# A change to a kernel

A Trainium2 kernel in Tile for eight cores. Each change is traced through the code before it is run; then its result is given, and at the end why.

## The reference

~~~python
import jax, jax.numpy as jnp
from jax import lax
import numpy as np
D_MODEL = 2048
BATCH = 1
SEQ = 256
DEPTH = 1
HEAD_DIM = 128
N_ATTN_HEADS = 8
ATTN_WIDTH = N_ATTN_HEADS * HEAD_DIM
CONV_CHANNELS = D_MODEL - ATTN_WIDTH
CONV_GROUPS = 8
MIX_WIDTH = ATTN_WIDTH + CONV_CHANNELS
IN_COLS = 3 * ATTN_WIDTH + 2 * CONV_CHANNELS
MOBA_BLOCK = 256
MOBA_TOPK = 3
Q_CHUNK = 64
CONV_WIDTH = 31
D_FF = 4 * D_MODEL
RMS_EPS = 1e-6
LN_EPS = 1e-5
kernel_name = 'hybrid_moba_conformer_layer'
def rms_norm(x, g):
    xf = x.astype(jnp.float32)
    y = xf * lax.rsqrt(jnp.mean(xf * xf, axis=-1, keepdims=True) + RMS_EPS)
    return (y * g.astype(jnp.float32)).astype(x.dtype)
def layer_norm(x, g, b):
    xf = x.astype(jnp.float32)
    mu = jnp.mean(xf, axis=-1, keepdims=True)
    var = jnp.mean(jnp.square(xf - mu), axis=-1, keepdims=True)
    y = (xf - mu) * lax.rsqrt(var + LN_EPS)
    return (y * g.astype(jnp.float32) + b.astype(jnp.float32)).astype(x.dtype)
def alibi_slopes(n_heads):
    return jnp.asarray(2.0 ** (-8.0 * np.arange(1, n_heads + 1) / n_heads), dtype=jnp.float32)
def moba_attention(q, k, v):
    B, H, S, Dh = q.shape
    L = MOBA_BLOCK
    n_blocks = -(-S // L)
    pad = n_blocks * L - S
    kp = jnp.pad(k, ((0, 0), (0, 0), (0, pad), (0, 0)))
    vp = jnp.pad(v, ((0, 0), (0, 0), (0, pad), (0, 0)))
    k_blk = kp.reshape(B, H, n_blocks, L, Dh)
    v_blk = vp.reshape(B, H, n_blocks, L, Dh)
    k_mean = jnp.mean(k_blk.astype(jnp.float32), axis=3)
    topk = min(MOBA_TOPK, n_blocks)
    scale = Dh ** -0.5
    slopes = alibi_slopes(H)
    n_chunks = S // Q_CHUNK
    q_chunks = q.reshape(B, H, n_chunks, Q_CHUNK, Dh).transpose(2, 0, 1, 3, 4)
    gather = jax.vmap(jax.vmap(lambda blocks, idx: blocks[idx]))
    neg_inf = -jnp.inf
    def chunk_fn(args):
        c, qc = args
        q0 = c * Q_CHUNK
        blk = q0 // L
        q_pos = q0 + jnp.arange(Q_CHUNK)
        gate = jnp.einsum('bhqd,bhnd->bhqn', qc.astype(jnp.float32), k_mean)
        gate = jnp.where(jnp.arange(n_blocks) < blk, gate, neg_inf)
        _, sel = lax.top_k(gate, topk)
        sel_valid = jnp.arange(topk) < blk
        k_sel = gather(k_blk, sel)
        v_sel = gather(v_blk, sel)
        s_sel = jnp.einsum('bhqd,bhqrld->bhqrl', qc, k_sel,
                           preferred_element_type=jnp.float32) * scale
        k_pos_sel = sel[..., None] * L + jnp.arange(L)
        dist_sel = jnp.abs(q_pos[None, None, :, None, None] - k_pos_sel).astype(jnp.float32)
        s_sel = jnp.where(sel_valid[:, None],
                          s_sel - slopes[None, :, None, None, None] * dist_sel, neg_inf)
        k_own = lax.dynamic_slice_in_dim(kp, blk * L, L, axis=2)
        v_own = lax.dynamic_slice_in_dim(vp, blk * L, L, axis=2)
        s_own = jnp.einsum('bhqd,bhld->bhql', qc, k_own,
                           preferred_element_type=jnp.float32) * scale
        k_pos_own = blk * L + jnp.arange(L)
        dist_own = jnp.abs(q_pos[:, None] - k_pos_own[None, :]).astype(jnp.float32)
        causal = k_pos_own[None, :] <= q_pos[:, None]
        s_own = jnp.where(causal, s_own - slopes[:, None, None] * dist_own, neg_inf)
        s = jnp.concatenate([s_sel.reshape(B, H, Q_CHUNK, topk * L), s_own], axis=-1)
        p = jax.nn.softmax(s, axis=-1)
        p_sel = p[..., :topk * L].reshape(B, H, Q_CHUNK, topk, L).astype(v.dtype)
        p_own = p[..., topk * L:].astype(v.dtype)
        out = (jnp.einsum('bhqrl,bhqrld->bhqd', p_sel, v_sel, preferred_element_type=jnp.float32)
               + jnp.einsum('bhql,bhld->bhqd', p_own, v_own, preferred_element_type=jnp.float32))
        return out.astype(qc.dtype)
    out = lax.map(chunk_fn, (jnp.arange(n_chunks), q_chunks))
    return out.transpose(1, 0, 3, 2, 4).reshape(B, S, H * Dh)
def conformer_conv(u, b_glu, w_dw, b_dw, ln_g, ln_b):
    u = u + b_glu
    val, gt = jnp.split(u, 2, axis=-1)
    h = val * jax.nn.sigmoid(gt)
    C = h.shape[-1]
    rhs = w_dw.reshape(CONV_WIDTH, 1, C)
    y = lax.conv_general_dilated(h, rhs, window_strides=(1,),
                                 padding=[(CONV_WIDTH - 1, 0)],
                                 dimension_numbers=('NWC', 'WIO', 'NWC'),
                                 feature_group_count=C)
    y = layer_norm(y + b_dw, ln_g, ln_b)
    return jax.nn.silu(y)
def setup_float32(seed: int = 0) -> dict:
    key = jax.random.key(0)
    ks = jax.random.split(key, 14)
    f32 = jnp.float32
    def nrm(k, shape, scale):
        return jax.random.normal(k, shape, f32) * scale
    def gain(k, shape):
        return 1.0 + 0.02 * jax.random.normal(k, shape, f32)
    return {
        'x': nrm(ks[0], (BATCH, SEQ, D_MODEL), 1.0),
        'g_mix_pre': gain(ks[1], (DEPTH, D_MODEL)),
        'w_in': nrm(ks[2], (DEPTH, D_MODEL, IN_COLS), D_MODEL ** -0.5),
        'b_glu': nrm(ks[3], (DEPTH, 2 * CONV_CHANNELS), 0.02),
        'w_dw': nrm(ks[4], (DEPTH, CONV_WIDTH, CONV_CHANNELS), CONV_WIDTH ** -0.5),
        'b_dw': nrm(ks[5], (DEPTH, CONV_CHANNELS), 0.02),
        'ln_conv_g': gain(ks[6], (DEPTH, CONV_CHANNELS)),
        'ln_conv_b': nrm(ks[7], (DEPTH, CONV_CHANNELS), 0.02),
        'w_out': nrm(ks[8], (DEPTH, MIX_WIDTH, D_MODEL), MIX_WIDTH ** -0.5),
        'g_mix_post': gain(ks[9], (DEPTH, D_MODEL)),
        'g_ffn_pre': gain(ks[10], (DEPTH, D_MODEL)),
        'w_ff1': nrm(ks[11], (DEPTH, D_MODEL, D_FF), D_MODEL ** -0.5),
        'w_ff2': nrm(ks[12], (DEPTH, D_FF, D_MODEL), D_FF ** -0.5),
        'g_ffn_post': gain(ks[13], (DEPTH, D_MODEL)),
    }
def reference_float32(x, g_mix_pre, w_in, b_glu, w_dw, b_dw, ln_conv_g, ln_conv_b, w_out,
              g_mix_post, g_ffn_pre, w_ff1, w_ff2, g_ffn_post):
    B, S, _ = x.shape
    h = x
    for l in range(DEPTH):
        a = rms_norm(h, g_mix_pre[l])
        proj = a @ w_in[l]
        q = proj[..., :ATTN_WIDTH]
        k = proj[..., ATTN_WIDTH:2 * ATTN_WIDTH]
        v = proj[..., 2 * ATTN_WIDTH:3 * ATTN_WIDTH]
        u = proj[..., 3 * ATTN_WIDTH:]
        to_heads = lambda t: t.reshape(B, S, N_ATTN_HEADS, HEAD_DIM).transpose(0, 2, 1, 3)
        attn = moba_attention(to_heads(q), to_heads(k), to_heads(v))
        conv = conformer_conv(u, b_glu[l], w_dw[l], b_dw[l], ln_conv_g[l], ln_conv_b[l])
        mixed = jnp.concatenate([attn, conv], axis=-1) @ w_out[l]
        h = h + rms_norm(mixed, g_mix_post[l])
        f = rms_norm(h, g_ffn_pre[l])
        f = jnp.square(jax.nn.relu(f @ w_ff1[l])) @ w_ff2[l]
        h = h + rms_norm(f, g_ffn_post[l])
    return h
_drawn_inputs = setup_float32
def setup_float32(seed=0):
    import zlib
    import numpy as np
    out = dict(_drawn_inputs(seed))
    spreads = {}
    factors = {'g_mix_pre': 3.007,
     'b_glu': 3.7,
     'ln_conv_g': 12.554,
     'ln_conv_b': 13.633,
     'g_mix_post': 3.733,
     'g_ffn_pre': 13.565,
     'g_ffn_post': 17.232,
     'b_dw': 5.899}
    for name, (base, spread) in spreads.items():
        noise = np.random.default_rng([zlib.crc32(name.encode()), seed]).standard_normal(out[name].shape)
        drawn = base * np.exp(spread * noise) if base else spread * noise
        out[name] = __import__('jax').numpy.asarray(drawn.astype(out[name].dtype))
    for name, factor in factors.items():
        out[name] = (out[name] * factor).astype(out[name].dtype)
    return out
def setup_inputs():
    return {k: jnp.asarray(v).astype(jnp.bfloat16) for k, v in setup_float32(0).items()}
def reference(**inputs):
    out = reference_float32(**{k: v.astype(jnp.float32) for k, v in inputs.items()})
    return jax.tree.map(lambda v: v.astype(jnp.bfloat16), out)
~~~

## The kernel

This version passes the check below.

~~~python
import concourse.tile as tile
import concourse.bass as bass
from concourse import mybir
from concourse.libnrt import PhysicalAddress, logical_to_physical_core_id
import numpy as np
G = [list(range(8))]
ALL = ("core_a", "core_b", "hbm")
F32 = mybir.dt.float32
BF = mybir.dt.bfloat16
AF = mybir.ActivationFunctionType
OP = mybir.AluOpType
AX = mybir.AxisListType
ET = mybir.EngineType
RMS_EPS = 1e-6
LN_EPS = 1e-5
QSCALE = 128.0 ** -0.5
def input_shard_spec():
    return {
        "x": (None, None, "hbm"),
        "g_mix_pre": (None, "hbm"),
        "w_dw": (None, None, ALL),
        "b_dw": (None, ALL),
        "ln_conv_g": (None, ALL),
        "ln_conv_b": (None, ALL),
        "w_ff1": (None, None, ALL),
        "w_ff2": (None, ALL, None),
    }
def peers(arm):
    base = arm.logical - arm.logical % 8
    return [PhysicalAddress.from_phys(logical_to_physical_core_id(base + r, arm.node_id_4), node_id=arm.node_id_4)
            for r in range(8)]
def kernel(tc, ins, outs):
    nc = tc.nc
    V, A, P, T = nc.vector, nc.scalar, nc.gpsimd, nc.tensor
    out = outs[0]
    def after(inst, dep):
        tc.add_manual_dep(
            inst.ins, dep.ins.name,
            mybir.DependencyInfo(mybir.DependencyClass.Sync, mybir.DependencyReason.DATA),
            reason="load order")
        return inst
    slopes = nc.inline_tensor(
        np.repeat((2.0 ** -np.arange(1.0, 9.0))[:, None], 128, 1).astype(np.float32), name="slopes")
    with tc.sbuf_pool(name="sb", bufs=1) as sb, \
         tc.psum_pool(name="acc", bufs=4) as pacc, \
         tc.psum_pool(name="tr", bufs=1) as ptr, \
         tc.psum_pool(name="sm", bufs=2) as psm, \
         tc.psum_pool(name="wm", bufs=1) as pwm, \
         tc.manual_schedule(engines={ET.PE, ET.DVE, ET.Activation, ET.Pool, ET.SP}):
        def t_(shape, dt, name):
            return sb.tile(list(shape), dt, name=name)
        def acc():
            return pacc.tile([128, 512], F32, name="acc")
        def small():
            return psm.tile([128, 512], F32, name="sm")
        def ttr():
            return ptr.tile([128, 1024], BF, name="pt")
        xh = t_([128, 2, 1024], BF, "xh")
        xv = ins["x"][0].rearrange("(i p) d -> p i d", p=128)
        veca = t_([39, 128], BF, "veca")
        vecb = t_([5, 128], BF, "vecb")
        for c in range(2):
            nc.scalar.dma_start(out=xh[:, :, 512 * c:512 * c + 512], in_=xv[:, :, 512 * c:512 * c + 512])
        pid = nc.sync.partition_id()
        par, pair = pid % 2, pid // 2
        win = t_([128, 5, 8, 256], BF, "win")
        wv = ins["w_in"][0].rearrange("(k p) c -> p k c", p=128)
        SEG = {"val": 3, "gate": 4, "k": 1, "q": 0, "v": 2}
        def load_win(s, hf):
            return nc.sync.dma_start(out=win[:, SEG[s], 4 * hf:4 * hf + 4, :],
                                     in_=wv[:, bass.ds(par * 8 + 4 * hf, 4), bass.ds(pair * 256 + SEG[s] * 1024, 256)])
        load_win("val", 0)
        load_win("val", 1)
        load_win("gate", 0)
        nc.scalar.dma_start(out=veca[0:8, :], in_=ins["g_mix_pre"][0].rearrange("(k p) -> k p", p=128))
        nc.scalar.dma_start(out=veca[8:39, :], in_=ins["w_dw"][0])
        A.preload_act_table_set("natural_log_exp_and_others")
        slope = t_([128, 1], F32, "slope")
        vpar = V.partition_id() % 2
        identf = t_([128, 128], F32, "identf")
        ident = t_([128, 128], BF, "ident")
        P.memset(identf[:], 0.0)
        P.affine_select(out=identf[:], in_=identf[:], pattern=[[-1, 128]], compare_op=OP.not_equal,
                        fill=1.0, base=0, channel_multiplier=1)
        P.tensor_copy(ident[:], identf[:])
        onesf = t_([128, 128], F32, "onesf")
        P.memset(onesf[:], 1.0)
        ones_mean = t_([8, 128], F32, "ones_mean")
        P.memset(ones_mean[:], 1.0 / 1024)
        onesb = t_([128, 1], BF, "onesb")
        P.memset(onesb[:], 1.0)
        eps_r = t_([128, 1], F32, "eps_r")
        P.memset(eps_r[:], RMS_EPS)
        eps_l = t_([128, 1], F32, "eps_l")
        P.memset(eps_l[:], LN_EPS)
        hp = [t_([128, 158], BF, f"hp{i}") for i in range(2)]
        P.memset(hp[0][:, 0:30], 0.0)
        dist = t_([128, 256], F32, "dist")
        sel = t_([128, 144], BF, "sel")
        perm = t_([128, 128], BF, "perm")
        sel8 = t_([8, 16, 8], BF, "sel8")
        selr = t_([128, 16], F32, "selr")
        msum = t_([128, 16, 8], F32, "msum")
        def consts2():
            P.iota(dist[:], pattern=[[1, 256]], base=-128, channel_multiplier=-1, allow_small_or_imprecise_dtypes=True)
            P.affine_select(out=dist[:], in_=dist[:], pattern=[[-1, 256]], compare_op=OP.is_ge,
                            fill=-1e30, base=128, channel_multiplier=1)
            P.memset(sel[:], 0.0)
        def consts3():
            identf_ct = identf[:].rearrange("p (r t) -> p t r", t=16)
            V.tensor_reduce(out=selr[:], in_=identf_ct, axis=AX.X, op=OP.add)
            V.tensor_copy(sel[:, 7:135].rearrange("p (t c) -> p t c", c=8)[:, :, 0], selr[:])
            V.tensor_reduce(out=selr[:], in_=identf[:].rearrange("p (t c) -> p t c", c=8), axis=AX.X, op=OP.add)
            V.tensor_scalar(out=msum[:], in0=selr[:].unsqueeze(2).broadcast_to([128, 16, 8]), scalar1=1.0 / 2048,
                            scalar2=None, op0=OP.mult)
            V.tensor_copy(perm[:].rearrange("p (t c) -> p c t", c=8), ident[:].rearrange("p (c t) -> p c t", t=16))
            V.tensor_copy(sel8[:], ident[0:8, 0:8].unsqueeze(1).broadcast_to([8, 16, 8]))
        ssr = t_([128, 4], F32, "ssr")
        rvg = [t_([128, 256], BF, f"rvg{i}") for i in range(2)]
        rkq = [t_([128, 256], BF, f"rkq{i}") for i in range(2)]
        rv = [t_([128, 128], BF, f"rv{i}") for i in range(2)]
        stg = [t_([8, 256], F32, f"stg{i}") for i in range(2)]
        rb = [t_([128, 4, 512], BF, f"rb{i}") for i in range(2)]
        rf = rb
        hT = [[t_([128, 8, 128], BF, f"hT{i}{j}") for j in range(2)] for i in range(2)]
        w1 = t_([128, 2, 2, 8, 512], BF, "w1")
        fin = [w1[:, 0, i].rearrange("p c n -> p (c n)")[:, 0:2048].rearrange("p (r n) -> p r n", r=8) for i in range(2)]
        xo2 = t_([128, 2, 256], BF, "xo")
        shared = [ssr] + rvg + rkq + rv + stg + rb + hT[0] + hT[1] + [w1, xo2]
        with tc.collective(replica_groups=G, shared_outs=[s[:] for s in shared], sems=24) as cc:
            sems = list(cc.sems)
            def send(dst, src, **kw):
                s = sems.pop(0)
                inc = cc.remote_dma_broadcast_einops(dst, src, remote_sem=s, **kw)
                return cc.wait_inc(s, inc, acquire=[dst])
            class Group:
                def __init__(self, *dsts):
                    self.sem, self.inc, self.dsts = sems.pop(0), 0, dsts
                def send(self, dst, src, **kw):
                    self.inc += cc.remote_dma_broadcast_einops(dst, src, remote_sem=self.sem, **kw)
                def wait(self):
                    cc.wait_inc(self.sem, self.inc, acquire=list(self.dsts))
            def pair_send(items):
                use = [sems.pop(0) for _ in items]
                for arm in tc.SwitchCoreId([ET.Pool], n=128):
                    ps = peers(arm)
                    r = arm.logical % 8
                    q = ps[r ^ 1]
                    assert q.die_id == ps[r].die_id
                    for (dst, src), s in zip(items, use):
                        cc.remote_dma_fused([bass.RemoteDMATransfer(
                            dma_engine_mask=0xffff, src=src(r % 2),
                            dst=bass.Dst(dst, rid=q.rid, pnc=q.pnc, write_sem=s.sem))])
                for (dst, src), s in zip(items, use):
                    cc.wait_inc(s, 16, acquire=[dst])
            warm = t_([128, 512], BF, "warm")
            V.memset(warm[:], 0.0)
            pw = pwm.tile([128, 512], F32, name="wm")
            def keep_warm(n):
                for _ in range(n):
                    T.matmul(pw[:], lhsT=warm[:, 0:128], rhs=warm[:], start=True, stop=True)
            keep_warm(5)
            pv = small()
            T.matmul(pv[:, 0:39], lhsT=veca[:], rhs=ident[0:39, 0:39], start=True, stop=True)
            vt = t_([128, 39], F32, "vt")
            V.tensor_copy(vt[:], pv[:, 0:39])
            vb = t_([128, 5], F32, "vb")
            bval, bgate = vb[:, 3:4], vb[:, 4:5]
            bdw, lng, lnb = vb[:, 0:1], vb[:, 1:2], vb[:, 2:3]
            def vec_b():
                p = small()
                T.matmul(p[:, 0:5], lhsT=vecb[:], rhs=ident[0:5, 0:5], start=True, stop=True)
                V.tensor_copy(vb[:], p[:, 0:5])
            xT = t_([128, 8, 256], BF, "xT")
            ssq = t_([128, 2, 2], F32, "ssq")
            sqj = t_([128, 512], BF, "sqj")
            wd = t_([128, 31, 128], BF, "wd")
            taps = list(range(31))
            def build_wd(eng, n):
                for t in [taps.pop(0) for _ in range(n)]:
                    if eng is A:
                        A.activation(out=wd[:, t, :], in_=ident[:], func=AF.Copy, scale=vt[:, 8 + t:9 + t])
                    else:
                        eng.tensor_scalar(out=wd[:, t, :], in0=ident[:], scalar1=vt[:, 8 + t:9 + t], scalar2=None, op0=OP.mult)
            for g in range(2):
                pt = ttr() if g == 0 else psm.tile([128, 1024], BF, name="sm")
                for kk in range(4):
                    k = 4 * g + kk
                    for i in range(2):
                        T.transpose(pt[:, 256 * kk + 128 * i:256 * kk + 128 * i + 128], xh[:, i, 128 * k:128 * k + 128], ident[:])
                for i in range(2):
                    sq_last = A.activation(out=sqj[:], in_=xh[:, i, 512 * g:512 * g + 512], func=AF.Square, accum_out=ssq[:, g, i:i + 1])
                for kk in range(4):
                    k = 4 * g + kk
                    if k >= 6:
                        A.activation(out=xT[:, k, :], in_=pt[:, 256 * kk:256 * kk + 256], func=AF.Copy, scale=vt[:, k:k + 1])
                    else:
                        V.tensor_scalar(out=xT[:, k, :], in0=pt[:, 256 * kk:256 * kk + 256], scalar1=vt[:, k:k + 1],
                                        scalar2=None, op0=OP.mult)
            ssq2 = ssq[:].rearrange("p g i -> p (g i)")
            svg = [t_([128, 2, 2, 128], BF, f"svg{i}") for i in range(2)]
            skq = [t_([128, 2, 2, 128], BF, f"skq{i}") for i in range(2)]
            sv = [t_([128, 2, 128], BF, f"sv{i}") for i in range(2)]
            pvg = [None, None]
            pkq = [None, None]
            pvv = [None, None]
            def proj(p, seg, i, k0, k1):
                for b in range(2):
                    for k in range(k0, k1):
                        T.matmul(p[:, 256 * i + 128 * b:256 * i + 128 * b + 128],
                                 lhsT=win[:, SEG[seg], k, 128 * b:128 * b + 128], rhs=xT[:, k, 128 * i:128 * i + 128],
                                 start=(i == 0 and b == 0 and k == 0), stop=(k == 7), skip_group_check=True)
            def proj_v(i):
                p = pvv[i] = acc()
                for k in range(8):
                    T.matmul(p[:, 0:256], lhsT=xT[:, k, 128 * i:128 * i + 128], rhs=win[:, SEG["v"], k, :],
                             start=(k == 0), stop=(k == 7))
            rsb = t_([128, 256], F32, "rsb")
            rs = t_([128, 2], F32, "rs")
            lnr = t_([128, 2], F32, "lnr")
            diag = t_([128, 2, 128], F32, "diag")
            def rbc(i, n):
                return rsb[:, 128 * i:128 * i + 128].unsqueeze(1).broadcast_to([128, n, 128])
            def evac_seg(dst, p, j, i, scale=None):
                src = p[:, 256 * i:256 * i + 256].rearrange("p (b t) -> p b t", b=2)
                if scale is None:
                    return V.tensor_tensor(out=dst[:, :, j, :], in0=src, in1=rbc(i, 2), op=OP.mult)
                return V.scalar_tensor_tensor(out=dst[:, :, j, :], in0=src, scalar=scale, in1=rbc(i, 2),
                                              op0=OP.mult, op1=OP.mult)
            pval, pgate, pk, pq = acc(), acc(), acc(), acc()
            for k0 in (0, 4):
                for i in range(2):
                    proj(pval, "val", i, k0, k0 + 4)
            for i in range(2):
                proj(pgate, "gate", i, 0, 4)
            pair_send([(ssr[:], lambda b: ssq2)])
            build_wd(P, 7)
            sst = t_([128, 4], F32, "sst")
            ss_in = V.tensor_tensor(out=sst[:], in0=ssq2, in1=ssr[:], op=OP.add)
            V.tensor_tensor(out=sst[:, 0:2], in0=sst[:, 0:2], in1=sst[:, 2:4], op=OP.add)
            A.activation(out=lnr[:], in_=sst[:, 0:2], func=AF.Ln, scale=1.0 / 2048, bias=eps_r[:])
            A.activation(out=rs[:], in_=lnr[:], func=AF.Exp, scale=-0.5)
            prs = small()
            for i in range(2):
                V.tensor_scalar(out=diag[:, i, :], in0=identf[:], scalar1=rs[:, i:i + 1], scalar2=None, op0=OP.mult)
                T.matmul(prs[:, 128 * i:128 * i + 128], lhsT=onesf[:], rhs=diag[:, i, :], start=True, stop=True)
            build_wd(A, 4)
            rsb_in = A.copy(rsb[:], prs[:, 0:256])
            build_wd(V, 7)
            load_win("gate", 1)
            after(load_win("k", 0), sq_last)
            load_win("k", 1)
            after(load_win("q", 0), ss_in)
            load_win("q", 1)
            nc.sync.dma_start(out=vecb[0:1, :], in_=ins["b_dw"][:, :])
            nc.sync.dma_start(out=vecb[1:2, :], in_=ins["ln_conv_g"][:, :])
            nc.sync.dma_start(out=vecb[2:3, :], in_=ins["ln_conv_b"][:, :])
            nc.sync.dma_start(out=vecb[3:5, :],
                              in_=ins["b_glu"][0].rearrange("(s c) -> s c", s=2)[:, bass.ds(pid * 128, 128)])
            for i in range(2):
                proj(pgate, "gate", i, 4, 8)
            evac_seg(svg[0], pval, 0, 0)
            evac_seg(svg[1], pval, 0, 1)
            evac_seg(svg[0], pgate, 1, 0)
            vg_out = evac_seg(svg[1], pgate, 1, 1)
            pair_send([(rvg[i][:], lambda b, i=i: svg[i][:, 1 - b].rearrange("p s t -> p (s t)")) for i in range(2)])
            after(load_win("v", 0), vg_out)
            load_win("v", 1)
            build_wd(V, 2)
            build_wd(A, len(taps))
            consts2()
            vg = [t_([128, 2, 128], F32, f"vg{i}") for i in range(2)]
            eg = [t_([128, 128], F32, f"eg{i}") for i in range(2)]
            def glu(i):
                own = svg[i][:, bass.ds(vpar, 1)].rearrange("p o s t -> p (o s) t")
                V.tensor_tensor(out=vg[i][:], in0=own, in1=rvg[i][:].rearrange("p (s t) -> p s t", s=2), op=OP.add)
                V.tensor_scalar(out=eg[i][:], in0=vg[i][:, 1, :], scalar1=bgate, scalar2=-40.0, op0=OP.add, op1=OP.max)
                A.activation(out=eg[i][:], in_=eg[i][:], func=AF.Exp, scale=-1.0)
                A.activation(out=eg[i][:], in_=eg[i][:], func=AF.Ln, bias=1.0)
                yield A.activation(out=eg[i][:], in_=eg[i][:], func=AF.Exp, scale=-1.0)
                d = V.scalar_tensor_tensor(out=hp[i][:, 30:158], in0=vg[i][:, 0, :], scalar=bval, in1=eg[i][:],
                                           op0=OP.add, op1=OP.mult)
                if i == 0:
                    V.tensor_copy(hp[1][:, 0:30], hp[0][:, 128:158])
                yield d
            yb = [t_([128, 2, 128], BF, f"yb{i}") for i in range(2)]
            y = [t_([128, 128], F32, f"y{i}") for i in range(2)]
            st = [t_([1, 256], F32, f"st{i}") for i in range(2)]
            pcv = [None, None]
            def conv(i):
                p = pcv[i] = acc()
                for t in range(31):
                    T.matmul(p[:, 0:128], lhsT=wd[:, t, :], rhs=hp[i][:, t:t + 128], start=(t == 0), stop=(t == 30))
                A.activation(out=yb[i][:, 0, :], in_=p[:, 0:128], func=AF.Identity, bias=bdw)
                A.activation(out=yb[i][:, 1, :], in_=p[:, 0:128], func=AF.Square, bias=bdw)
            def conv_y(i):
                V.tensor_scalar(out=y[i][:], in0=pcv[i][:, 0:128], scalar1=bdw, scalar2=None, op0=OP.add)
            def stats(i):
                p = small()
                T.matmul(p[0:1, 0:256], lhsT=onesb[:], rhs=yb[i][:].rearrange("p a t -> p (a t)"), start=True, stop=True)
                d = V.tensor_copy(st[i][:], p[0:1, 0:256])
                send(stg[i][:], st[i][:], repeat="R p f -> S (R p) f")
                return d
            def proj_k(i):
                proj(pk, "k", i, 0, 8)
            def evac_k(i):
                return evac_seg(skq[i], pk, 0, i)
            def proj_q(i):
                proj(pq, "q", i, 0, 8)
            def evac_q(i):
                return evac_seg(skq[i], pq, 1, i, QSCALE)
            def send_kqv(i):
                pair_send([(rkq[i][:], lambda b: skq[i][:, 1 - b].rearrange("p s t -> p (s t)")),
                           (rv[i][:], lambda b: sv[i][:, 1 - b])])
            kq = [t_([128, 2, 128], BF, f"kq{i}") for i in range(2)]
            vtk = [t_([128, 128], BF, f"v{i}") for i in range(2)]
            def kq_sum(i):
                own = skq[i][:, bass.ds(vpar, 1)].rearrange("p o s t -> p (o s) t")
                V.tensor_tensor(out=kq[i][:], in0=own, in1=rkq[i][:].rearrange("p (s t) -> p s t", s=2), op=OP.add)
            def v_evac(i):
                return A.activation(out=sv[i][:].rearrange("p b d -> p (b d)"), in_=pvv[i][:, 0:256], func=AF.Copy, scale=rs[:, i:i + 1])
            def v_sum(i):
                own = sv[i][:, bass.ds(vpar, 1)].rearrange("p o d -> p (o d)")
                V.tensor_tensor(out=vtk[i][:], in0=own, in1=rv[i][:], op=OP.add)
            mix = [[t_([128, 128], BF, f"mix{i}{s}") for s in range(2)] for i in range(2)]
            pbf = [None, None]
            def scores(i):
                n = 128 * (i + 1)
                ps = small()
                for b in range(i + 1):
                    T.matmul(ps[:, 128 * b:128 * b + 128], lhsT=kq[i][:, 1, :], rhs=kq[b][:, 0, :], start=True, stop=True)
                s_ = t_([128, n], F32, f"s{i}")
                V.scalar_tensor_tensor(out=s_[:], in0=dist[:, 256 - n:256], scalar=slope[:], in1=ps[:, 0:n],
                                       op0=OP.mult, op1=OP.add)
                m_ = t_([128, 1], F32, f"m{i}")
                yield V.tensor_reduce(out=m_[:], in_=s_[:], axis=AX.X, op=OP.max, negate=True)
                sm_ = t_([128, 1], F32, f"sum{i}")
                yield A.activation(out=s_[:], in_=s_[:], func=AF.Exp, bias=m_[:], accum_out=sm_[:])
                r_ = t_([128, 1], F32, f"r{i}")
                V.reciprocal(r_[:], sm_[:])
                p_ = pbf[i] = t_([128, n], BF, f"p{i}")
                yield V.tensor_scalar(out=p_[:], in0=s_[:], scalar1=r_[:], scalar2=None, op0=OP.mult)
            def lnorm(i):
                pl = small()
                T.matmul(pl[:, 0:256], lhsT=ones_mean[:], rhs=stg[i][:], start=True, stop=True)
                msq = t_([128, 128], F32, f"msq{i}")
                var = t_([128, 128], F32, f"var{i}")
                yield A.activation(out=msq[:], in_=pl[:, 0:128], func=AF.Square)
                V.tensor_tensor(out=y[i][:], in0=y[i][:], in1=pl[:, 0:128], op=OP.subtract)
                V.scalar_tensor_tensor(out=var[:], in0=msq[:], scalar=-1.0, in1=pl[:, 128:256], op0=OP.mult, op1=OP.add)
                yield V.tensor_scalar(out=var[:], in0=var[:], scalar1=0.0, scalar2=None, op0=OP.max)
                A.activation(out=var[:], in_=var[:], func=AF.Ln, bias=eps_l[:])
                yield A.activation(out=var[:], in_=var[:], func=AF.Exp, scale=-0.5)
                V.scalar_tensor_tensor(out=y[i][:], in0=y[i][:], scalar=lng, in1=var[:], op0=OP.mult, op1=OP.mult)
                yield V.tensor_scalar(out=y[i][:], in0=y[i][:], scalar1=lnb, scalar2=-40.0, op0=OP.add, op1=OP.max)
                A.activation(out=msq[:], in_=y[i][:], func=AF.Exp, scale=-1.0)
                A.activation(out=msq[:], in_=msq[:], func=AF.Ln, bias=1.0)
                yield A.activation(out=msq[:], in_=msq[:], func=AF.Exp, scale=-1.0)
                yield V.tensor_tensor(out=mix[i][1][:], in0=y[i][:], in1=msq[:], op=OP.mult)
            def attend(i):
                n = 128 * (i + 1)
                pp = ttr()
                for b in range(i + 1):
                    T.transpose(pp[:, 128 * b:128 * b + 128], pbf[i][:, 128 * b:128 * b + 128], ident[:])
                pT = t_([128, n], BF, f"pT{i}")
                yield V.tensor_copy(pT[:], pp[:, 0:n])
                po = small()
                for b in range(i + 1):
                    T.matmul(po[:, 0:128], lhsT=vtk[b][:], rhs=pT[:, 128 * b:128 * b + 128], start=(b == 0), stop=(b == i))
                yield A.copy(mix[i][0][:], po[:, 0:128])
            def run(*gens):
                gens = list(gens)
                last = None
                while gens:
                    for g in list(gens):
                        try:
                            last = next(g)
                        except StopIteration:
                            gens.remove(g)
                return last
            wo = t_([128, 2, 2048], BF, "wo")
            spid = pid
            def load_wo(s):
                return nc.sync.dma_start(out=wo[:, s, :], in_=ins["w_out"][0][bass.ds(spid * 128 + s * 1024, 128), :])
            xo = t_([128, 2, 256], BF, "xop")
            xab = t_([16, 2, 4, 2, 256], BF, "xab")
            gpm = t_([128, 256], BF, "gpm")
            gff = t_([128, 256], BF, "gff")
            gfp = t_([128, 256], BF, "gfp")
            def load_own():
                for b in range(2):
                    for i in range(2):
                        nc.sync.dma_start(out=xab[:, b, :, i, :],
                                          in_=ins["x"][0][bass.ds(pair * 32 + 16 * b + 128 * i, 16), :].rearrange("t (c n) -> t c n", c=4))
            def send_own():
                s_ = sems.pop(0)
                for arm in tc.SwitchCoreId([ET.Pool], n=128):
                    ps = peers(arm)
                    r = arm.logical % 8
                    b = r % 2
                    for w, q in ((b, ps[r]), (1 - b, ps[r ^ 1])):
                        for c in range(4):
                            cc.remote_dma_fused([bass.RemoteDMATransfer(
                                dma_engine_mask=0xffff, src=xab[:, w, c].rearrange("t i n -> t (i n)"),
                                dst=bass.Dst(xo2[64 * b + 16 * c:64 * b + 16 * c + 16].rearrange("p i n -> p (i n)"), rid=q.rid, pnc=q.pnc,
                                             write_sem=s_.sem))])
                cc.wait_inc(s_, 128, acquire=[xo2[:]])
            gv = t_([8, 3, 256], BF, "gv")
            def load_gains():
                for n, nm in enumerate(("g_mix_post", "g_ffn_pre", "g_ffn_post")):
                    nc.sync.dma_start(out=gv[:, n, :], in_=ins[nm][0].rearrange("(c n) -> c n", c=8))
            def spread_gains():
                p = small()
                p2 = small()
                for n, o in enumerate((p[:, 0:256], p[:, 256:512], p2[:, 0:256])):
                    T.matmul(o, lhsT=sel8[:].rearrange("g t c -> g (t c)"), rhs=gv[:, n, :], start=True, stop=True)
                A.copy(gpm[:], p[:, 0:256])
                A.copy(gff[:], p[:, 256:512])
                A.copy(gfp[:], p2[:, 0:256])
                V.tensor_tensor(out=gg[:], in0=gpm[:], in1=gff[:], op=OP.mult)
            def pre_mid():
                p = small()
                T.matmul(p[:], lhsT=perm[:], rhs=xo2[:].rearrange("p i n -> p (i n)"), start=True, stop=True)
                A.copy(xo[:].rearrange("p i n -> p (i n)"), p[:])
                V.tensor_tensor(out=xgf[:], in0=xo[:], in1=gff[:].unsqueeze(1).broadcast_to([128, 2, 256]), op=OP.mult)
            w1v = ins["w_ff1"][0].rearrange("(c j p) f -> p j c f", p=128, j=2)
            w2 = t_([128, 4, 8, 512], BF, "w2")
            w2v = ins["w_ff2"][0].rearrange("(k p) c -> p k c", p=128)
            def load_w1(hf, q):
                j, c0 = q // 2, 4 * (q % 2)
                return nc.sync.dma_start(out=w1[:, hf, j, c0:c0 + 4], in_=w1v[:, j, c0:c0 + 4, 512 * hf:512 * hf + 512])
            def load_w2(c, hf):
                return nc.sync.dma_start(out=w2[:, c, 4 * hf:4 * hf + 4, :],
                                         in_=w2v[:, 4 * hf:4 * hf + 4, 512 * c:512 * c + 512])
            so = [t_([128, 4, 512], BF, f"so{i}") for i in range(2)]
            pops = [None, None]
            def oproj(i, s):
                if s == 0:
                    pops[i] = [acc() for _ in range(4)]
                for c in range(4):
                    T.matmul(pops[i][c][:], lhsT=mix[i][s][:], rhs=wo[:, s, 512 * c:512 * c + 512],
                             start=(s == 0), stop=(s == 1))
            def oevac(i):
                g = Group(rb[i][:])
                for c in range(4):
                    if c % 2:
                        e = A.copy(so[i][:, c, :], pops[i][c][:])
                    else:
                        e = V.tensor_copy(so[i][:, c, :], pops[i][c][:])
                    g.send(rb[i][:, c, :], so[i][:, c, :], rearrange="R (S t) n -> S (R t) n")
                    yield e
                g.wait()
            def rsum(py, recv, c):
                for hh in range(2):
                    off = 2 * c + hh
                    m = T.matmul(py[:, 0:256], lhsT=sel[:, 7 - off:135 - off], rhs=recv[:, c, 256 * hh:256 * hh + 256],
                                 start=(c == 0 and hh == 0), stop=(c == 3 and hh == 1))
                return m
            gg = t_([128, 256], F32, "gg")
            xgf = t_([128, 2, 256], F32, "xgf")
            yg = [t_([128, 256], F32, f"yg{i}") for i in range(2)]
            ygf = t_([128, 256], F32, "ygf")
            h = [t_([128, 256], F32, f"h{i}") for i in range(2)]
            sqo = t_([128, 256], BF, "sqo")
            ss1 = t_([128, 2], F32, "ss1")
            ss2 = t_([128, 2], F32, "ss2")
            ss3 = t_([128, 2], F32, "ss3")
            l1 = [t_([128, 2], F32, f"l1{i}") for i in range(2)]
            l2 = [t_([128, 4], F32, f"l2{i}") for i in range(2)]
            l3 = [t_([128, 2], F32, f"l3{i}") for i in range(2)]
            hg = [t_([128, 256], BF, f"hg{i}") for i in range(2)]
            fT = [t_([128, 2, 128], BF, f"fT{i}") for i in range(2)]
            msum2 = msum[:].rearrange("p t c -> p (t c)")
            pys = [None, None]
            def osum(i):
                py = pys[i] = small()
                for c in range(4):
                    m = rsum(py, rb[i], c)
                return m
            def mid(i):
                py = pys[i]
                yield A.activation(out=sqo[:], in_=py[:, 0:256], func=AF.Square, accum_out=ss1[:, i:i + 1])
                V.tensor_tensor(out=ygf[:], in0=py[:, 0:256], in1=gg[:], op=OP.mult)
                pm = small()
                T.matmul(pm[:, 0:1], lhsT=msum2, rhs=ss1[:, i:i + 1], start=True, stop=True)
                A.activation(out=l1[i][:, 0:1], in_=pm[:, 0:1], func=AF.Ln, bias=eps_r[:])
                A.activation(out=l1[i][:, 1:2], in_=l1[i][:, 0:1], func=AF.Exp, scale=-0.5)
                yield V.scalar_tensor_tensor(out=hg[i][:], in0=ygf[:], scalar=l1[i][:, 1:2], in1=xgf[:, i, :], op0=OP.mult, op1=OP.add)
                pth = ttr()
                for j in range(2):
                    T.transpose(pth[:, 128 * j:128 * j + 128], hg[i][:, 128 * j:128 * j + 128], ident[:])
                for j in range(2):
                    d = A.copy(fT[i][:, j, :].rearrange("p (c t) -> p t c", t=16),
                               pth[:, 128 * j:128 * j + 128].rearrange("p (t c) -> p t c", c=8))
                    send(hT[i][j][:], fT[i][:, j, :], repeat="R p f -> S p R f")
                yield d
                V.tensor_tensor(out=yg[i][:], in0=py[:, 0:256], in1=gpm[:], op=OP.mult)
                V.scalar_tensor_tensor(out=h[i][:], in0=yg[i][:], scalar=l1[i][:, 1:2], in1=xo[:, i, :], op0=OP.mult, op1=OP.add)
                yield A.activation(out=sqo[:], in_=h[i][:], func=AF.Square, accum_out=ss2[:, i:i + 1])
                pm2 = small()
                T.matmul(pm2[:, 0:1], lhsT=msum2, rhs=ss2[:, i:i + 1], start=True, stop=True)
                A.activation(out=l2[i][:, 0:1], in_=pm2[:, 0:1], func=AF.Ln, bias=eps_r[:])
                A.activation(out=l2[i][:, 1:2], in_=l2[i][:, 0:1], func=AF.Exp, scale=-2.0)
                yield V.tensor_scalar(out=l2[i][:, 2:3], in0=l2[i][:, 0:1], scalar1=-1.0, scalar2=None, op0=OP.mult)
            act = [t_([128, 8, 128], BF, f"act{i}") for i in range(2)]
            xhf = xh[:].rearrange("p i d -> p (i d)").bitcast(F32)
            rl = [xhf[:, 512 * b:512 * b + 512] for b in range(2)]
            def ff1(i, hf):
                bank = acc()
                for j in range(2):
                    for c in range(8):
                        rhs = hT[i][j][:, :, 16 * c:16 * c + 16]
                        for m in range(4):
                            mm = T.matmul(bank[:, 128 * m:128 * m + 128],
                                          lhsT=w1[:, hf, j, c, 128 * m:128 * m + 128], rhs=rhs,
                                          start=(j == 0 and c == 0 and m == 0), stop=(j == 1 and c == 7),
                                          skip_group_check=True)
                        if c % 4 == 3:
                            yield mm
                r_ = rl[hf]
                A.activation(out=r_, in_=bank[:], func=AF.Relu)
                yield V.tensor_tensor(out=act[i][:, 4 * hf:4 * hf + 4, :].rearrange("p m t -> p (m t)"), in0=r_, in1=r_, op=OP.mult)
            sf = so
            def ff2(i, c, grp, fine=False):
                for hh in range(2):
                    p = acc()
                    o = 256 * hh
                    for m in range(8):
                        mm = T.matmul(p[:, 0:256], lhsT=act[i][:, m, :], rhs=w2[:, c, m, o:o + 256], start=(m == 0), stop=(m == 7))
                    if hh:
                        V.tensor_copy(sf[i][:, c, o:o + 256], p[:, 0:256])
                    else:
                        A.copy(sf[i][:, c, o:o + 256], p[:, 0:256])
                    if fine:
                        grp.send(rf[i][:, c, o:o + 256], sf[i][:, c, o:o + 256], rearrange="R (S t) n -> S (R t) n")
                if not fine:
                    grp.send(rf[i][:, c, :], sf[i][:, c, :], rearrange="R (S t) n -> S (R t) n")
                return mm
            fo = hg
            fg = ygf
            pfs = [None, None]
            def fsum(i, cs):
                if pfs[i] is None:
                    pfs[i] = small()
                for c in cs:
                    rsum(pfs[i], rf[i], c)
            def fnorm(i):
                pf = pfs[i]
                A.activation(out=sqo[:], in_=pf[:, 0:256], func=AF.Square, accum_out=ss3[:, i:i + 1])
                V.tensor_tensor(out=fg[:], in0=pf[:, 0:256], in1=gfp[:], op=OP.mult)
                pm3 = small()
                T.matmul(pm3[:, 0:1], lhsT=msum2, rhs=ss3[:, i:i + 1], start=True, stop=True)
                A.activation(out=l3[i][:, 0:1], in_=pm3[:, 0:1], func=AF.Ln, scale=l2[i][:, 1:2], bias=eps_r[:])
                A.activation(out=l3[i][:, 1:2], in_=l3[i][:, 0:1], func=AF.Exp, scale=-0.5, bias=l2[i][:, 2:3])
                V.scalar_tensor_tensor(out=fo[i][:], in0=fg[:], scalar=l3[i][:, 1:2], in1=h[i][:], op0=OP.mult, op1=OP.add)
                for q in range(2):
                    ps = slice(64 * q, 64 * q + 64)
                    send(fin[i][ps], fo[i][ps], repeat="R p f -> S p R f")
                ov = out[0][128 * i:128 * i + 128, :].rearrange("(r t) (c n) -> t c r n", t=16, c=8)
                for q in range(2):
                    ps = slice(64 * q, 64 * q + 64)
                    nc.sync.dma_start(out=ov[8 * q:8 * q + 8].rearrange("t c r n -> (t c) r n"), in_=fin[i][ps])
            proj_k(0)
            proj_k(1)
            vec_b()
            consts3()
            gl0, gl1 = glu(0), glu(1)
            next(gl0)
            d = next(gl1)
            after(load_wo(0), d)
            load_wo(1)
            nc.sync.dma_start(out=slope[:], in_=slopes[:, :].rearrange("h p -> p h")[:, bass.ds(pid, 1)])
            load_gains()
            load_own()
            proj_q(0)
            next(gl0)
            evac_k(0)
            evac_q(0)
            next(gl1)
            pair_send([(rkq[0][:], lambda b: skq[0][:, 1 - b].rearrange("p s t -> p (s t)"))])
            send_own()
            keep_warm(2)
            conv(0)
            evac_k(1)
            spread_gains()
            proj_v(0)
            conv_y(0)
            d = stats(0)
            v_evac(0)
            pair_send([(rv[0][:], lambda b: sv[0][:, 1 - b])])
            kq_sum(0)
            sc0 = scores(0)
            next(sc0)
            conv(1)
            next(sc0)
            next(sc0)
            conv_y(1)
            ln0, ln1 = lnorm(0), lnorm(1)
            at0, at1 = attend(0), attend(1)
            next(ln0)
            v_sum(0)
            next(at0)
            d1 = stats(1)
            after(load_w1(0, 0), d1)
            load_w1(0, 1)
            next(ln0)
            next(at0)
            proj_q(1)
            next(ln0)
            evac_q(1)
            proj_v(1)
            d = next(ln0)
            after(load_w1(0, 2), d)
            load_w1(0, 3)
            v_evac(1)
            pair_send([(rkq[1][:], lambda b: skq[1][:, 1 - b].rearrange("p s t -> p (s t)")),
                       (rv[1][:], lambda b: sv[1][:, 1 - b])])
            next(ln0)
            pre_mid()
            next(ln1)
            oproj(0, 0)
            next(ln0)
            kq_sum(1)
            next(ln1)
            sc1 = scores(1)
            next(sc1)
            oproj(0, 1)
            next(ln1)
            oe0, oe1 = oevac(0), oevac(1)
            next(oe0)
            next(oe0)
            next(sc1)
            next(oe0)
            next(oe0)
            next(oe0, None)
            next(sc1)
            v_sum(1)
            next(ln1)
            next(at1)
            next(ln1)
            next(at1)
            next(ln1)
            oproj(1, 0)
            keep_warm(2)
            d = osum(0)
            after(load_w1(1, 0), d)
            m0, m1 = mid(0), mid(1)
            next(m0)
            oproj(1, 1)
            next(m0)
            next(oe1)
            next(oe1)
            keep_warm(2)
            next(m0)
            next(oe1)
            next(oe1)
            next(oe1, None)
            keep_warm(6)
            next(m0)
            next(m0)
            f0, f1 = ff1(0, 0), ff1(0, 1)
            d = next(f0)
            after(load_w1(1, 1), d)
            load_w1(1, 2)
            osum(1)
            next(m1)
            d = next(f0)
            next(m1)
            d = next(f0)
            after(load_w1(1, 3), d)
            next(f0)
            next(f0)
            next(m1)
            next(f1)
            next(m1)
            d = next(f1)
            after(load_w2(0, 0), d)
            load_w2(0, 1)
            next(m1)
            run(f1)
            d = run(ff1(1, 0))
            load_w2(1, 0)
            load_w2(1, 1)
            load_w2(2, 0)
            load_w2(2, 1)
            load_w2(3, 0)
            load_w2(3, 1)
            run(ff1(1, 1))
            g0 = Group(rf[0][:])
            for c in range(4):
                ff2(0, c, g0)
            g0.wait()
            g1, g2 = Group(rf[1][:, 0:3]), Group(rf[1][:, 3])
            ff2(1, 0, g1)
            fsum(0, range(4))
            fnorm(0)
            ff2(1, 1, g1)
            ff2(1, 2, g1)
            g1.wait()
            ff2(1, 3, g2, True)
            fsum(1, range(3))
            g2.wait()
            fsum(1, (3,))
            fnorm(1)
~~~

## The check

Each version is built for the chip and then run in the instruction-level simulator with its race detector on. The run must end, and the outputs must be finite and agree with the reference within bounds. A version can fail by a data race, a semaphore race, a deadlock, NaN or inf, wrong values, a read of memory that it has not written, or a refusal by the build. The simulator fills memory that was never written with NaN and refuses most reads of bytes that still belong to an earlier tile. Tile gives a tile its slot at its first write; tiles of one tag take their slots in the order in which the code first writes them, while other ready work may be reordered; a deadlock over slots is found when the kernel is built.

## Change 1, to the kernel above

~~~diff
--- before.py
+++ after.py
@@ -127,7 +127,7 @@
         fin = [w1[:, 0, i].rearrange("p c n -> p (c n)")[:, 0:2048].rearrange("p (r n) -> p r n", r=8) for i in range(2)]
         xo2 = t_([128, 2, 256], BF, "xo")
         shared = [ssr] + rvg + rkq + rv + stg + rb + hT[0] + hT[1] + [w1, xo2]
-        with tc.collective(replica_groups=G, shared_outs=[s[:] for s in shared], sems=24) as cc:
+        with tc.collective(replica_groups=G, shared_outs=[s[:] for s in shared], sems=25) as cc:
             sems = list(cc.sems)
             def send(dst, src, **kw):
                 s = sems.pop(0)
@@ -234,7 +234,7 @@
             for i in range(2):
                 proj(pgate, "gate", i, 0, 4)
             pair_send([(ssr[:], lambda b: ssq2)])
-            build_wd(P, 7)
+            build_wd(P, 9)
             sst = t_([128, 4], F32, "sst")
             ss_in = V.tensor_tensor(out=sst[:], in0=ssq2, in1=ssr[:], op=OP.add)
             V.tensor_tensor(out=sst[:, 0:2], in0=sst[:, 0:2], in1=sst[:, 2:4], op=OP.add)
@@ -247,6 +247,7 @@
             build_wd(A, 4)
             rsb_in = A.copy(rsb[:], prs[:, 0:256])
             build_wd(V, 7)
+            consts3()
             load_win("gate", 1)
             after(load_win("k", 0), sq_last)
             load_win("k", 1)
@@ -264,10 +265,7 @@
             evac_seg(svg[0], pgate, 1, 0)
             vg_out = evac_seg(svg[1], pgate, 1, 1)
             pair_send([(rvg[i][:], lambda b, i=i: svg[i][:, 1 - b].rearrange("p s t -> p (s t)")) for i in range(2)])
-            after(load_win("v", 0), vg_out)
-            load_win("v", 1)
-            build_wd(V, 2)
-            build_wd(A, len(taps))
+            build_wd(A, 7)
             consts2()
             vg = [t_([128, 2, 128], F32, f"vg{i}") for i in range(2)]
             eg = [t_([128, 128], F32, f"eg{i}") for i in range(2)]
@@ -560,63 +558,64 @@
                 for q in range(2):
                     ps = slice(64 * q, 64 * q + 64)
                     nc.sync.dma_start(out=ov[8 * q:8 * q + 8].rearrange("t c r n -> (t c) r n"), in_=fin[i][ps])
+            vec_b()
             proj_k(0)
             proj_k(1)
-            vec_b()
-            consts3()
+            build_wd(V, len(taps))
+            load_gains()
+            nc.sync.dma_start(out=slope[:], in_=slopes[:, :].rearrange("h p -> p h")[:, bass.ds(pid, 1)])
+            load_own()
+            after(load_win("v", 0), vg_out)
+            load_win("v", 1)
             gl0, gl1 = glu(0), glu(1)
             next(gl0)
             d = next(gl1)
             after(load_wo(0), d)
             load_wo(1)
-            nc.sync.dma_start(out=slope[:], in_=slopes[:, :].rearrange("h p -> p h")[:, bass.ds(pid, 1)])
-            load_gains()
-            load_own()
+            send_own()
+            evac_k(0)
             proj_q(0)
             next(gl0)
-            evac_k(0)
             evac_q(0)
             next(gl1)
             pair_send([(rkq[0][:], lambda b: skq[0][:, 1 - b].rearrange("p s t -> p (s t)"))])
-            send_own()
-            keep_warm(2)
+            spread_gains()
+            evac_k(1)
+            pre_mid()
             conv(0)
-            evac_k(1)
-            spread_gains()
+            conv_y(0)
             proj_v(0)
-            conv_y(0)
-            d = stats(0)
+            stats(0)
             v_evac(0)
             pair_send([(rv[0][:], lambda b: sv[0][:, 1 - b])])
             kq_sum(0)
             sc0 = scores(0)
             next(sc0)
-            conv(1)
             next(sc0)
             next(sc0)
-            conv_y(1)
+            conv(1)
             ln0, ln1 = lnorm(0), lnorm(1)
             at0, at1 = attend(0), attend(1)
             next(ln0)
-            v_sum(0)
+            conv_y(1)
             next(at0)
             d1 = stats(1)
             after(load_w1(0, 0), d1)
             load_w1(0, 1)
             next(ln0)
+            v_sum(0)
             next(at0)
+            next(ln0)
             proj_q(1)
-            next(ln0)
             evac_q(1)
-            proj_v(1)
+            pair_send([(rkq[1][:], lambda b: skq[1][:, 1 - b].rearrange("p s t -> p (s t)"))])
             d = next(ln0)
             after(load_w1(0, 2), d)
             load_w1(0, 3)
+            proj_v(1)
+            next(ln0)
             v_evac(1)
-            pair_send([(rkq[1][:], lambda b: skq[1][:, 1 - b].rearrange("p s t -> p (s t)")),
-                       (rv[1][:], lambda b: sv[1][:, 1 - b])])
-            next(ln0)
-            pre_mid()
+            pair_send([(rv[1][:], lambda b: sv[1][:, 1 - b])])
             next(ln1)
             oproj(0, 0)
             next(ln0)
~~~

### Trace

1. The diff, hunk by hunk.
   - `sems=24` becomes 25.
   - `build_wd(P, 7)` becomes 9, writing `wd` taps.
   - `consts3()` is called after `build_wd(V, 7)`. It writes `selr`, `sel`, `msum`, `perm`, `sel8`.
   - The `v` loads leave the first block. `build_wd(V, 2)` goes, and the second Scalar build becomes 7 taps. `consts2()` stays there.
   - The tail is reordered: `vec_b`, the last taps, `load_gains`, `slope`, `load_own`, `v` loads, `send_own`, `evac_k`, `spread_gains`, `pre_mid`, the position of `conv(1)`, and `v_sum(0)`. The pair send of `rkq[1]` and `rv[1]` is split in two. Tags touched are `acc` (4 slots), `sm` (2) and `pt` (1).

2. Do the semaphores suffice? Pops from `sems`: `ssr` 1, `rvg` 2 (3), `send_own` 1 (4), `rkq[0]` 1 (5), `stats(0)` 1 (6), `rv[0]` 1 (7), `stats(1)` 1 (8), `rkq[1]` 1 (9), `rv[1]` 1 (10), `oevac` two groups (12), `mid` four sends (16), `g0`, `g1`, `g2` (19), `fnorm` four sends (23). Twenty-three of 25 are used; splitting the pair keeps two pops. Each core pops in the same program order, so each name lands on the same semaphore everywhere. Each send has its own semaphore or a `Group` total, so no wait can be met by a different transfer's count.

3. Are all 31 taps built once? Pool takes taps 0-8, Scalar 9-12, Vector 13-19, Scalar 20-26, and `build_wd(V, len(taps))` takes 27-30, since `len(taps)` is then 4. The list is empty before `conv(0)`, whose matmuls read `wd[:, 0]`, `wd[:, 15]` and `wd[:, 30]`. All are written before that in the code.

4. Do the operands of `consts3()` exist at its new place? It reads `identf` and `ident`, made near the top by Pool, and it writes its own results on Vector. `selr` is reused within one engine, and the second reduce follows the copy that reads the first result; the tracked dependencies order these. All operands are in SBUF. Nothing unwritten is read here.

5. What of `sel`, which both constants functions write? The code of `consts3` has `V.tensor_copy(sel[:, 7:135].rearrange("p (t c) -> p t c", c=8)[:, :, 0], selr[:])`, putting ones at columns 7, 15, up to 127 on selected partitions. The code of `consts2` has `P.memset(sel[:], 0.0)`, covering all 144 columns. In the passing code `consts2()` came before the tail where `consts3()` was called, so zeros went first and ones second. Now the call `consts3()` stands before `load_win("gate", 1)`, while `consts2()` stands after the `rvg` pair send. The program order is ones, then zeros.

6. Could the order come out otherwise, or is it a race? Both are writes to one tile, tracked as write after write; the memset on Pool must wait for the Vector copy. So the order is fixed and no race arises: on every schedule `sel` ends as all zeros. No later line writes `sel`; its other uses are the `lhsT=sel[:, 7 - off:135 - off]` reads in `rsum`.

7. What does this do downstream? `osum(i)` calls `rsum` for c = 0 to 3, with off = 0 to 7, each matmul taking 128 columns of `sel`. With zero weights `py[:, 0:256]` is 0 for finite `rb`. In `mid`, `ss1` is 0; `pm` is 0; `l1` is exp(-0.5 ln 1e-6), about 1000, finite because of `bias=eps_r[:]`. `yg` is 0, so `h[i]` equals `xo`, which is x with no mixer contribution. `fsum` reads the same `sel`, so `pfs` is 0 and `ss3` is 0. The `Ln` sees `l2[:, 1:2]` times 0 plus 1e-6, finite; `fo` is 0 times a finite scale plus `h`, again x. The output is a bf16 copy of x, whereas the reference adds two normalised branches with gains of about 3.7 and 17.2.

8. Does anything stop the run earlier? The `acc` slots: `pval`, `pgate`, `pk`, `pq` fill four. `conv(0)` takes the slot of `pval`, `proj_v(0)` that of `pgate`, `conv(1)` that of `pk` (its last reader `evac_k(1)` now precedes `conv(0)`), and `proj_v(1)` one released earlier (`conv_y(0)` and `v_evac(0)` come before it). `oproj(0, 0)` needs the four again: `conv_y(0)`, `v_evac(0)`, `conv_y(1)`, `evac_q(1)`, `v_evac(1)` all come before it. No cycle.

9. The `sm` slots: `spread_gains` uses two, and `pre_mid` needs the first, freed by the Scalar copies placed before it. `lnorm(0)` holds one while `stats(1)` takes the other, released by the copy to `st`. The second `next(ln0)` then frees its own before `po`. All releases precede their reuse in the code, so this closes.

10. Are the moved reads fed? `spread_gains` reads `gv` and `sel8`; both are written earlier. `pre_mid` reads `perm`, `xo2` and `gff`: `perm` by `consts3`, `xo2` by `send_own` with its wait for 128, `gff` by `spread_gains`. `send_own` reads `xab`, loaded by `load_own`. `proj_v(0)` reads `win` segment 2, loaded by then. `v_sum(0)` precedes the second stage of `at0`, which reads `vtk[0]`. `vec_b` precedes `glu`. Across cores, `send_own` on Pool depends only on loads, so the wait in `pre_mid` cannot depend on a peer's later work.

11. Weighing: every other move closes by program order and tracked dependencies. The overwritten `sel` is certain on every schedule, builds normally, leaves all values finite, and leaves the output equal to x. The forecast is finite but wrong values.

Verdict before the run: it gives wrong values (chance of passing: 3 in 100).

### Result

The version gave wrong values.

~~~text
AssertionError: relative error 9.983415e-01 > 2e-2
assert 0.998341513155585 < 0.02
~~~

## Trying a fix

Steps 5 to 7 found it: the 9.983415e-01 against the 2e-2 bound is the output left close to x when `sel` ends as zeros. The new place of `consts3()` set it off. The zero fill must come before its `sel` copy; directly behind the tile's allocation suits every later order.

~~~diff
--- before.py
+++ after.py
@@ -98,4 +98,5 @@
         dist = t_([128, 256], F32, "dist")
         sel = t_([128, 144], BF, "sel")
+        P.memset(sel[:], 0.0)
         perm = t_([128, 128], BF, "perm")
         sel8 = t_([8, 16, 8], BF, "sel8")
@@ -106,5 +107,4 @@
             P.affine_select(out=dist[:], in_=dist[:], pattern=[[-1, 256]], compare_op=OP.is_ge,
                             fill=-1e30, base=128, channel_multiplier=1)
-            P.memset(sel[:], 0.0)
         def consts3():
             identf_ct = identf[:].rearrange("p (r t) -> p t r", t=16)
~~~

The only zero fill of `sel` now precedes the Vector copy, so columns 7 to 127 keep their ones and the outer columns stay zero when `rsum` reads them. The fill reads nothing, adds no tile, slot or semaphore, and Vector waits only for an early Pool instruction. The remaining risk is a value fault that the zero `sel` masked in the mixer or feed-forward branch; the slot order, the 31 taps and the moved reads give no sign of one. Chance of passing: 94 in 100.

The patched version passed the check.

The patched version passed, so values, build and race detector are clean in the simulator; it was not run on a chip. The patch cures the fault and keeps the early `consts3()` and every other move of the change. It gives up nothing of it: one Pool fill is issued earlier. Calling `consts2()` ahead of `consts3()` would also mend it. No run tested the other hunks alone.

## Why change 1 failed

The rule is that the last ordered write decides the bytes that it covers. It comes from the code and from Tile's write tracking, which keeps two overlapping writes to one tile in the order in which the code gives them. In the original kernel the call order, `consts2()` before `consts3()`, protected these lines. A chip would compute the same wrong output, since the program itself asks for it (not run).

The trace in hindsight. The forecast was right. Step 5 decided it by setting the call of `consts3()` against that of `consts2()`; step 6 ruled out a race, and step 7 carried the zeros to the output. Steps 5, 6 and 7 hold. Recounted: 23 semaphore pops, 9 + 4 + 7 + 7 + 4 = 31 taps and offsets 0 to 7. The failing run reached the comparison, and the patched version passed with the same slots and moved reads, so the slot questions of steps 8 and 9 and the unwritten-read question of step 10 are settled for the simulator. The check found no second fault behind the zeros. Step 10 is too short where it says that `send_own` depends only on loads. That holds for the data it sends, but on Pool it also stands behind the `rvg` pair send, whose source `svg` is scaled by `rsb` and so waits for the peer's `ssr`. That is earlier work of the peer, so the conclusion about later work stands.

To carry over. When a helper that fills part of a tile is moved earlier, or the line that clears the tile is moved later, check that the clear still comes first. Dependency tracking keeps the two writes in program order, so a clear that now comes second silently erases the values.
